# A change to a kernel

A Trainium2 kernel in raw Bass. Each change is traced through the code before it is run; then its result is given, and at the end why.

## The inputs

From the reference program:

~~~python
D_MODEL = 1024
BATCH = 1
SEQ = 256
DEPTH = 2
D_FF = 2816
EPS = 1e-6
FOURIER_GROUPS = 8
FOURIER_GROUP_DIM = 128
FOURIER_WIDTH = FOURIER_GROUPS * FOURIER_GROUP_DIM
DIL_PAIRS = ((128, 1), (512, 4), (2048, 16))
DIL_HEADS_PER_GROUP = 2
DIL_HEAD_DIM = 64
DIL_HEADS = DIL_HEADS_PER_GROUP * len(DIL_PAIRS)
DIL_WIDTH = DIL_HEADS * DIL_HEAD_DIM
DIL_OUT_WIDTH = DIL_HEADS_PER_GROUP * DIL_HEAD_DIM
DIFF_HEADS = 4
DIFF_HEAD_DIM = 64
DIFF_QK_WIDTH = DIFF_HEADS * 2 * DIFF_HEAD_DIM
DIFF_V_DIM = 2 * DIFF_HEAD_DIM
DIFF_V_WIDTH = DIFF_HEADS * DIFF_V_DIM
SUBLN_EPS = 1e-5
Q_BLOCK = 128
IN_WIDTH = FOURIER_WIDTH + 3 * DIL_WIDTH + 2 * DIFF_QK_WIDTH + DIFF_V_WIDTH
N_BRANCHES = 3
NUM_BUCKETS = 32
MAX_DISTANCE = 1024
N_BIAS_HEADS = DIL_HEADS + DIFF_HEADS
NEG_INF = -1e30
DEPTH_2 = 1
MOBA_HEADS = 8
MOBA_HEAD_DIM = 128
MOBA_WIDTH = MOBA_HEADS * MOBA_HEAD_DIM
MOBA_BLOCK = 256
MOBA_TOPK = 3
MOBA_QCHUNK = 32
ROPE_DIM = MOBA_HEAD_DIM // 4
ROPE_THETA = 500000.0
def setup_inputs(seed=0):
    out = dict(first_inputs(seed))
    for name, value in second_inputs(seed + 1).items():
        if name != "x":
            out[name + "_2"] = value
    return out
def setup_inputs(seed=0):
    import zlib
    import numpy as np
    out = dict(_drawn_inputs(seed))
    spreads = {}
    factors = {}
    for name, (base, spread) in spreads.items():
        noise = np.random.default_rng([zlib.crc32(name.encode()), seed]).standard_normal(out[name].shape)
        drawn = base * np.exp(spread * noise) if base else spread * noise
        out[name] = jnp.asarray(drawn.astype(out[name].dtype))
    for name, factor in factors.items():
        out[name] = (out[name] * factor).astype(out[name].dtype)
    return out
~~~

## The kernel

This version passes the check below. Parts that the changes do not touch are left out, as marked.

~~~python
import math
from contextlib import ExitStack
import concourse.bass as bass
from concourse import mybir
import numpy as np
F32 = mybir.dt.float32
U32 = mybir.dt.uint32
I32 = mybir.dt.int32
F32R = mybir.dt.float32r
ALU = mybir.AluOpType
ACT = mybir.ActivationFunctionType
AX = mybir.AxisListType
P = 128
TOK = 256
TT = TOK // P
D = 1024
DC = D // P
# ... lines 18 to 28 left out
DIL_GROUPS, DIL_SLOTS, DH = 3, 2, 64
DIFF_HEADS = 4
BIAS_HEADS = DIL_GROUPS * DIL_SLOTS + DIFF_HEADS
BUCKETS, MAX_DISTANCE = 32, 1024
QK_CHUNKS = 2 * DIL_GROUPS + 2 * DIFF_HEADS
# ... lines 34 to 45 stand in the diff
RANK = 16
ROT = 32
# ... lines 48 to 58 left out
PAIRS = DC // 2
CAP = 64
# ... lines 61 to 63 left out
FFN1, QK0, V10, V20, G0, OUT0, FFN2 = 0, 66, 80, 88, 96, 133, 141
# ... lines 65 to 80 left out
K_ID, K_ONES, K_EPS, KONST = 0, 128, 384, 392
# ... lines 82 to 91 left out
AT_BIAS, AT_RING, AT_UNITS, AT_HS, AT_REST = 4384, 9504, 21792, 29984, 34080
SBUF_BASE, SBUF_FLOATS = 16512, 53208
def build(nc, stream, experts, x_in, konst_in, ada_in, c_in, layer_in, lam_in, cols_in, relb_in, onehot_in, konst1_in,
          konst2_in, norm_in, bias_rows, out):
    with ExitStack() as ctx:
        def sb(name, at, shape, dt=F32):
# ... lines 98 to 101 left out
        def sem(name):
            return ctx.enter_context(nc.semaphore(name))
# ... lines 104 to 119 left out
        hs = sb("hs", AT_HS, [P, DC, 2, TOK], F32R)
# ... lines 121 to 136 left out
        qk = rest("qk", 4096, QK_CHUNKS, TOK)
        vc = rest("vc", 7680, TT, 512)
        vb = rest("vb", 8704, TT, 384)
        a_tok = rest("a_tok", 9472, TT, D)
        S = [rest(f"S{i}", 11520 + 768 * i, 768) for i in range(3)] + [rest("S3", 0, 768)]
        C_MAX, C_SUM, C_REC = (8, 10, 28, 18), (12, 14, 30, 20), (24, 26, 59, 22)
        PT = [rest("PT0", 13824, 768), rest("PT1", 14592, 768), rest("PT2", 1536, 768)]
        oc = rest("oc", 15360, DIFF_HEADS, TOK)
        ocs = rest("ocs", 16384, DIFF_HEADS, 2, TOK, dt=F32R)
        obs = rest("obs", 1024, 2, TOK, dt=F32R)
# ... lines 147 to 228 left out
        rtok = small[:, 16:18]
        osum = small[:, 48:56]
        ps = ctx.enter_context(nc.psum_tensor("ps", [P, 8, 512], F32))
        ident = konst[:, K_ID:K_ID + P]
# ... lines 233 to 240 left out
        before = konst2[:, K2_BEFORE:K2_BEFORE + P]
# ... lines 242 to 252 left out
        def level_banks(v):
            return 0 if v == RAW_LEVEL + 1 else 4 if v == len(LEVELS) else 2 * ((v + 1) % 2)
# ... lines 255 to 261 stand in the diff
        BIAS_BANKS = (5, 3, 4, 7)
        LAST_BANKS = ((6, 7), (2, 5))
# ... lines 264 to 281 left out
        rtok_ready, rtok_taken = sem("rtok_ready"), sem("rtok_taken")
        qk_ready = sem("qk_ready")
        qk_taken, gates_scaled = sem("qk_taken"), sem("gates_scaled")
        gate_ready, gate_moved, up_ready, up_moved = sem("gate_ready"), sem("gate_moved"), sem("up_ready"), sem("up_moved")
# ... lines 286 to 292 stand in the diff
        ob_ready, ob_hi, ob_taken = sem("ob_ready"), sem("ob_hi"), sem("ob_taken")
        oc_ready, oc_taken = sem("oc_ready"), sem("oc_taken")
# ... lines 295 to 497 left out
        def _(a):
            def round_unit(l, k, g=0):
                t, pos = place_of(l, k)
                if pos == 0:
                    a.wait_ge(tile_landed[t % RING], landed_count(t, g))
                behind = 3 if l < LAYERS and FFN2 <= k < FFN2 + 3 else 4
                a.wait_ge(unit_started, l * LU + g * 12 + (k + 6 - behind))
                nc.scalar.activation(u_hi[buffer_of(l, k)][:, :], raw_unit(l, k), ACT.Copy).then_inc(unit_hi, 1)
# ... lines 506 to 522 left out
            def root(q, eps, bank=SSUM):
                a.wait_ge(ssum_ready, q + 1)
                nc.scalar.activation(std[:, 0:TOK], ps[:, bank, 0:TOK], ACT.Sqrt, bias=eps_col[eps],
                                     scale=1.0 / D).then_inc(std_ready, 1)
# ... lines 527 to 590 left out
            def first_unit(k):
                if k > 0:
                    a.wait_ge(tile_landed[0], 16)
                nc.scalar.activation(u_hi[k][:, :], ring[:, 0, k * UNIT:(k + 1) * UNIT], ACT.Copy).then_inc(unit_hi, 1)
            def take_vec(g):
                a.wait_ge(vec_ready, g + 1)
                nc.scalar.activation(vecs[0:BIAS_HEADS, g, :], ps[0:BIAS_HEADS, VEC_BANKS[g], :], ACT.Copy).then_inc(vec_taken, 1)
# ... lines 598 to 607 left out
            for l in range(LAYERS):
                ffn(l, 0)
                round_x(l * 3 + 1, LP_MIX)
                def take_proj(r):
# ... lines 612 to 620 stand in the diff
                        n = 512 - half * P
                        nc.scalar.activation(a_tok[:, t, P + half * 512:P + half * 512 + n], ps[:, SECOND_VALUES[2 * half + t], 0:n],
                                             ACT.Copy, scale=f).then_inc(proj_taken, 1)
                round_unit(l, QK0 + 2)
                for r in range(QK_CHUNKS):
                    round_unit(l, QK0 + r + 3)
                    if r == 1:
                        root(l * 3 + 1, EPS1, FSUM)
                def exps(u):
                    a.wait_ge(max_ready, l * UNITS + u + 1)
                    cm, cs, su = C_MAX[u % 4], C_SUM[u % 4], S[u % 4]
                    if u < DIL_UNITS:
                        nc.scalar.activation(su[:, :], su[:, :], ACT.Exp, bias=small[:, cm:cm + 1], accum_out=small[:, cs:cs + 1]).then_inc(exp_ready, 1)
                    else:
                        for m in range(2):
                            half = su[:, m * TOK:(m + 1) * TOK]
                            e = nc.scalar.activation(half, half, ACT.Exp, bias=small[:, cm + m:cm + m + 1], accum_out=small[:, cs + m:cs + m + 1])
# ... lines 638 to 646 stand in the diff
                        a.wait_ge(lamdot_ready, l + 1)
                        nc.scalar.activation(small[:, 2:4], small[:, 0:2], ACT.Exp).then_inc(lamexp_ready, 1)
                    if c == 2:
                        exps(0)
                    if c == 3:
                        exps(1)
                    if c == 5:
# ... lines 654 to 681 stand in the diff
                    nc.scalar.activation(fsin[:, j % 2, :, 0:P - 1], pq[:, :, COSINES:TOK], ACT.Copy).then_inc(sines_taken, 1)
                def round_four(j):
                    a.wait_ge(four_made, l * (FOURIER_GROUPS // 2) + j + 1)
                    nc.scalar.activation(fours[:, 2 * j:2 * j + 2, 0, :], fraw[:, j % 2, :, :], ACT.Copy).then_inc(four_hi, 1)
                for g in range(FOURIER_GROUPS):
                    a.wait_ge(dft1_ready, l * FOURIER_GROUPS + g + 1)
                    nc.scalar.activation(dft1[:, g % 2, :], ps[:, 4 + g % 2, 0:TOK], ACT.Copy).then_inc(dft1_taken, 1)
                    if g == 0:
                        take_proj(PROJ - 1)
                    if g == 2:
                        a.wait_ge(ossum_ready, l + 1)
                        nc.scalar.activation(osum, osum, ACT.Sqrt, bias=eps_col[SUBLN_EPS], scale=1.0 / P).then_inc(ostd_ready, 1)
# ... lines 694 to 701 left out
                nc.scalar.activation(ocs[:, :, 0, :], ps[:, 0:2, :].rearrange("p a (b c) -> p (a b) c", c=TOK), ACT.Copy, scale=small[:, 6:7]).then_inc(oc_hi, 1)
                def round_merged(m):
                    a.wait_ge(merged_made, l * DC + m + 1)
                    nc.scalar.activation(ms[:, m, 0, :], mraw[:, m % 2, :], ACT.Copy).then_inc(merged_hi, 1)
# ... lines 706 to 762 left out
            def soft_half(i):
                part = gtmp[:, i * 512:(i + 1) * 512]
# ... lines 765 to 767 left out
                nc.scalar.activation(part, part, ACT.Exp, scale=-1.0).then_inc(sp_ready, 1)
            def exps2(u):
                a.wait_ge(max_ready, U0 + u + 1)
                for m, (lo, hi) in enumerate(((0, 128), (128, 384))):
                    cm, cs, part = C_MAX[u % 3] + m, C_SUM[u % 3] + m, mS[u % 3][:, lo:hi]
                    e = nc.scalar.activation(part, part, ACT.Exp, bias=small[:, cm:cm + 1], accum_out=small[:, cs:cs + 1])
                e.then_inc(exp_ready, 1)
            for u in range(HEADS + 3):
# ... lines 776 to 778 left out
                if 2 <= u < HEADS + 2:
                    a.wait_ge(pt_ready, U0 + u - 1)
                    nc.scalar.activation(mPT[:, u % 2, :], ps[:, 4, 0:384], ACT.Copy).then_inc(pt_taken, 1)
                if u >= 3:
                    a.wait_ge(oa_ready, u - 2)
                    nc.scalar.activation(oas[:, u - 3, 0, :], ps[:, 6 + (u - 3) % 2, 0:TOK], ACT.Copy).then_inc(oa_hi, 1)
# ... lines 785 to 792 left out
            def decay(v):
# ... lines 794 to 796 left out
                nc.scalar.activation(expd[:, :], gtmp[:, :], ACT.Exp, scale=1.0 / 16).then_inc(decay_ready, 1)
# ... lines 798 to 805 left out
            round_unit(L, GLA_UNITS[0][0] + 3)
# ... lines 807 to 810 left out
                    if n == 0:
                        decay(v + 1)
# ... lines 813 to 819 stand in the diff
            for i in range(OUTS):
                a.wait_ge(go_ready, i + 1)
                nc.scalar.activation(sq[:, 2 * i:2 * i + 2, :], ps[:, 4 + i, :].rearrange("p (a b) -> p a b", b=TOK), ACT.Square).then_inc(osq_ready, 1)
            def round_merged2(m):
                a.wait_ge(merged_made, L * DC + m + 1)
                nc.scalar.activation(ms2[:, m, 0, :], mraw2[:, m % 2, :], ACT.Copy).then_inc(merged_hi, 1)
# ... lines 826 to 832 left out
            def root_heads(i):
                a.wait_ge(ossum_ready, L + i + 1)
                nc.scalar.activation(std[:, i * 512:(i + 1) * 512], ps[:, i, :], ACT.Sqrt, bias=eps_col[EPS2], scale=1.0 / GLA_DV).then_inc(ostd_ready, 1)
            def round_go(i):
                a.wait_ge(go_made, i + 1)
                nc.scalar.activation(gos[:, 2 * i:2 * i + 2, 0, :], go[:, 2 * i:2 * i + 2, :], ACT.Copy).then_inc(go_hi, 1)
# ... lines 839 to 864 left out
            nc.scalar.activation(rlog[:, :], ps[:, 0, 0:TOK], ACT.Copy).then_inc(route_taken, 1)
# ... lines 866 to 878 left out
            for i, bank in enumerate((0, 7)):
                part = slice(i * CAP, (i + 1) * CAP)
# ... lines 881 to 947 left out
        def _(v):
            step = Steps(v, dve_step)
            L, Q = LAYERS, LAYERS * 3
            def low_unit(l, k, g=0):
                v.wait_ge(unit_hi, unit_count(l, k, g))
                b = buffer_of(l, k)
                nc.vector.tensor_tensor(u_lo[b][:, :], raw_unit(l, k), u_hi[b][:, :].bitcast(F32), ALU.subtract).then_inc(unit_lo, 1)
# ... lines 955 to 1069 left out
            def first_low(k):
                v.wait_ge(unit_hi, k + 1)
                nc.vector.tensor_tensor(u_lo[k][:, :], ring[:, 0, k * UNIT:(k + 1) * UNIT], u_hi[k][:, :].bitcast(F32), ALU.subtract).then_inc(unit_lo, 1)
# ... lines 1073 to 1081 left out
            for l in range(LAYERS):
# ... lines 1083 to 1085 left out
                for r in range(QK_CHUNKS):
# ... lines 1087 to 1098 left out
                    if r == 6:
                        v.wait_ge(rtok_ready, l + 1)
                        nc.vector.tensor_copy(rtok, ps[:, 7, 0:TOK].rearrange("p (a b) -> p a b", b=P)[:, :, 0]).then_inc(rtok_taken, 1)
# ... lines 1102 to 1106 left out
                def set_lambda():
# ... lines 1108 to 1110 left out
                    step(nc.vector.tensor_tensor(small[:, 4:5], small[:, 3:4], small[:, 5:6], ALU.subtract))
                def scores(u):
# ... lines 1113 to 1119 stand in the diff
                        bi = bias[:, head:head + 5:2, qt, :]
# ... lines 1121 to 1127 stand in the diff
                                                   op1=ALU.add).then_inc(scores_made, 1)
                    v.wait_ge(scores_made, l * UNITS + u + 1)
                    c = C_MAX[u % 4]
                    if u < DIL_UNITS:
                        op = nc.vector.tensor_reduce(small[:, c:c + 1], S[u % 4][:, :], AX.X, ALU.max, negate=True)
                    else:
                        op = nc.vector.tensor_reduce(small[:, c:c + 2], dst, AX.X, ALU.max, negate=True)
                    op.then_inc(max_ready, 1)
                def probs(u):
                    v.wait_ge(exp_ready, l * UNITS + u + 1)
                    cs, cr, su = C_SUM[u % 4], C_REC[u % 4], S[u % 4]
                    if u < DIL_UNITS:
                        step(nc.vector.reciprocal(small[:, cr:cr + 1], small[:, cs:cs + 1]))
                        op = nc.vector.tensor_scalar(su[:, :], su[:, :], small[:, cr:cr + 1], None, ALU.mult)
                    else:
                        step(nc.vector.reciprocal(small[:, cr:cr + 2], small[:, cs:cs + 2]))
                        step(nc.vector.tensor_scalar(su[:, TOK:512], su[:, TOK:512], small[:, cr + 1:cr + 2], small[:, 4:5], ALU.mult, ALU.mult))
                        op = nc.vector.scalar_tensor_tensor(out=su[:, 0:TOK], in0=su[:, 0:TOK], scalar=small[:, cr:cr + 1],
                                                            in1=su[:, TOK:512], op0=ALU.mult, op1=ALU.add)
                    op.then_inc(probs_ready, 1)
                for c in range(DC - 1):
                    low_unit(l, V10 + c + 3)
                    if c == 1:
                        v.wait_ge(bias_landed, TT * 16)
                        scores(0)
                    if c == 2:
                        scores(1)
                    if c == 3:
                        probs(0)
                    if c == 4:
                        scores(2)
# ... lines 1159 to 1177 stand in the diff
                    sines, dst = fsin[:, j % 2, :, 0:P - 1], fraw[:, j % 2, :, :]
                    nc.vector.tensor_copy(dst[:, :, 0:COSINES:P], cosines[:, :, 0:COSINES:P])
                    nc.vector.tensor_tensor(dst[:, :, 1:P], cosines[:, :, 1:P], sines, ALU.add)
                    nc.vector.tensor_tensor(dst[:, :, TOK - 1:P:-1], cosines[:, :, 1:P], sines, ALU.subtract).then_inc(four_made, 1)
                def low_four(j):
                    v.wait_ge(four_hi, l * (FOURIER_GROUPS // 2) + j + 1)
                    nc.vector.tensor_tensor(fours[:, 2 * j:2 * j + 2, 1, :], fraw[:, j % 2, :, :], fours[:, 2 * j:2 * j + 2, 0, :].bitcast(F32),
                                            ALU.subtract).then_inc(four_ready, 1)
                for hh in range(DIFF_HEADS):
                    v.wait_ge(oc_taken, l * DIFF_HEADS + hh + 1)
# ... lines 1188 to 1196 left out
                nc.vector.tensor_tensor(heads, heads, osum.unsqueeze(2).to_broadcast([P, 2 * DIFF_HEADS, P]), ALU.mult).then_inc(oc_made, 1)
# ... lines 1198 to 1208 left out
                nc.vector.scalar_tensor_tensor(out=ocs[:, :, 1, :], in0=oc_columns, scalar=small[:, 6:7], in1=ocs[:, :, 0, :].bitcast(F32),
                                               op0=ALU.mult, op1=ALU.subtract).then_inc(yc_ready, 1)
                def low_merged(m):
                    v.wait_ge(merged_hi, l * DC + m + 1)
                    nc.vector.tensor_tensor(ms[:, m, 1, :], mraw[:, m % 2, :], ms[:, m, 0, :].bitcast(F32), ALU.subtract).then_inc(merged_ready, 1)
# ... lines 1214 to 1316 left out
            for u in range(HEADS + 4):
# ... lines 1318 to 1328 left out
                if 1 <= u <= HEADS:
                    w = u - 1
                    cs, cr, su = C_SUM[w % 3], C_REC[w % 3], mS[w % 3]
# ... lines 1332 to 1628 left out
        def _(pe):
# ... lines 1630 to 1641 left out
            def products(dst, hi, lo, x_hi, x_lo, first, last, begin=False):
                mm = mm_(dst, hi, x_hi, start=first, stop=False, skip_group_check=True)
                if begin:
                    mm.then_inc(unit_started, 1)
                mm_(dst, hi, x_lo, start=False, stop=False, skip_group_check=True)
                return mm_(dst, lo, x_hi, start=False, stop=last, skip_group_check=True)
            def unit(l, k, g=0):
                pe.wait_ge(unit_lo, unit_count(l, k, g))
                b = buffer_of(l, k)
                return u_hi[b], u_lo[b]
            def project(l, k, dst, src, g=0, n=DC, h_count=None):
                hi, lo = unit(l, k, g)
# ... lines 1654 to 1659 left out
            def project_wide(l, k, bank, src, g=0, h_count=None):
                hi, lo = unit(l, k, g)
# ... lines 1662 to 1670 left out
            def project_two(l, k, bank, h_count):
                first, second = unit(l, k), unit(l, k + 1)
                for b in range(OUTS):
                    pe.wait_ge(h_ready, h_count + b)
                    for i, (hi, lo) in enumerate((first, second)):
                        for c in (2 * b, 2 * b + 1):
                            cs = slice(c * P, (c + 1) * P)
                            mm = products(ps[:, bank, i * TOK:(i + 1) * TOK], hi[:, cs], lo[:, cs], hs[:, c, 0, :], hs[:, c, 1, :], i == c == 0, c == DC - 1,
                                          begin=c == (0 if i == 0 else DC - 2))
                return mm
            def gate_and_up(l, k, h_count):
                first, second = unit(l, k), unit(l, k + 1)
                for b in range(OUTS):
                    pe.wait_ge(h_ready, h_count + b)
                    for i, (hi, lo) in enumerate((first, second)):
                        for c in (2 * b, 2 * b + 1):
                            cs = slice(c * P, (c + 1) * P)
# ... lines 1688 to 1693 left out
            def project_tok(l, k, c, banks, widths, last, h_count=None):
                hi, lo = unit(l, k)
                if h_count is not None:
                    pe.wait_ge(h2_ready, h_count)
                for half, n in enumerate(widths):
                    cs = slice(half * 512, half * 512 + n)
                    for t in range(TT):
                        ts = slice(t * P, (t + 1) * P)
                        dst = ps[:, banks[2 * half + t], 0:n]
                        mm = mm_(dst, hs[:, c, 0, ts], hi[:, cs], start=c == 0, stop=False, skip_group_check=True)
                        if half == 0 and t == 0:
                            mm.then_inc(unit_started, 1)
                        mm_(dst, hs[:, c, 0, ts], lo[:, cs], start=False, stop=False, skip_group_check=True)
                        mm = mm_(dst, hs[:, c, 1, ts], hi[:, cs], start=False, stop=last, skip_group_check=True)
                        if last:
                            mm.then_inc(proj_ready, 1)
            def ffn(l, f):
# ... lines 1711 to 1718 left out
                def down_bank(i, k, b, g=0, first=False, last=False, begin=False):
                    a = (i - 1) % 4
                    hi, lo = unit(l, k, g)
                    for m in (2 * b, 2 * b + 1):
                        cs = slice(m * P, (m + 1) * P)
# ... lines 1724 to 1781 left out
            for l in range(LAYERS):
                ffn(l, 0)
                project_two(l, QK0, 0, l * 12 + 5).then_inc(qk_ready, 1)
                for r in range(1, QK_CHUNKS // 2):
                    if r >= 4:
                        pe.wait_ge(qk_taken, l * (QK_CHUNKS // 2) + r - 3)
                    project(l, QK0 + 2 * r, ps[:, r % 4, 0:TOK], hs)
                    if r == 1:
                        sum_partitions(l * 3 + 1, FSUM)
                    project(l, QK0 + 2 * r + 1, ps[:, r % 4, TOK:2 * TOK], hs).then_inc(qk_ready, 1)
                    if r == 2:
                        pe.wait_ge(rstd_ready, l * 3 + 2)
                        for t in range(TT):
# ... lines 1795 to 1809 stand in the diff
                    else:
                        pe.wait_ge(scores_made, l * UNITS + DIL_SLOTS)
                    for g in range(DIL_GROUPS):
                        for half in range(DIL_SLOTS):
                            rows = slice(half * DH, (half + 1) * DH)
                            mm = mm_(ps[:, 2 * half + g // 2, g % 2 * TOK:(g % 2 + 1) * TOK], qk[rows, g, qt * P:(qt + 1) * P],
                                     qk[rows, DIL_GROUPS + g, :], start=True, stop=True)
                            if g == DIL_GROUPS - 1:
# ... lines 1818 to 1827 stand in the diff
                    hh, qt = divmod(u - DIL_UNITS, TT)
                    if qt == 0 and hh == 0:
                        pe.wait_ge(ob_taken, l + 1)
                    if qt == 0 and hh >= 1:
                        pe.wait_ge(oc_taken, l * DIFF_HEADS + hh)
                    for i in range(2):
                        mm = mm_(ps[:, 6, qt * P:(qt + 1) * P], PT[u % 3][:, i * P:(i + 1) * P], vc[:, i, hh * P:(hh + 1) * P],
                                 start=i == 0, stop=i == 1)
                    if qt == 1:
                        mm.then_inc(oc_ready, 1)
                def paired_values(qt):
                    pe.wait_ge(pt_taken, l * UNITS + DIL_SLOTS * (qt + 1))
                    for i in range(6):
                        for half in range(DIL_SLOTS):
                            hd = 2 * (i // 2) + half
                            mm = mm_(ps[half * DH:(half + 1) * DH, 6, qt * P:(qt + 1) * P], vb[:, i % 2, hd * DH:(hd + 1) * DH],
# ... lines 1844 to 1872 stand in the diff
                    j, half = divmod(g, 2)
                    if half == 0 and j >= 2:
# ... lines 1875 to 1880 left out
                for g in range(FOURIER_GROUPS):
                    if g >= 2:
                        pe.wait_ge(dft1_taken, l * FOURIER_GROUPS + g - 1)
# ... lines 1884 to 1892 stand in the diff
                    if g >= 1:
                        dft_channels(g - 1)
                    if g == 5:
                        pe.wait_ge(oc_made, l + 1)
                        for i in range(2 * DIFF_HEADS):
                            mm = nc.tensor.transpose(ps[:, i // 4, i % 4 * P:(i % 4 + 1) * P], oc[:, i // 2, i % 2 * P:(i % 2 + 1) * P], ident)
# ... lines 1899 to 1910 left out
                for m in range(DC):
# ... lines 1912 to 1925 left out
                    branch(m, 33, ps[:, b0 + 3, 0:TOK], ocs, DIFF_HEADS).then_inc(ys_ready, 1)
                pe.wait_ge(merged_made, l * DC + DC - 1)
                def out_part(m, part, begin):
                    hi, lo = unit(l, OUT0 + m)
# ... lines 1930 to 1942 left out
                        mm.then_inc(out_ready, 1)
# ... lines 1944 to 1950 stand in the diff
            mm_(ps[:, SSUM, 0:TOK], ones, sqsum[:, :], start=True, stop=True).then_inc(ssum_ready, 1)
            pe.wait_ge(konst2_landed, 16)
# ... lines 1953 to 1971 stand in the diff
            def soft_inputs(i):
                for hh in (2 * i, 2 * i + 1):
                    mm = mm_(ps[:, 5, hh % 2 * TOK:(hh % 2 + 1) * TOK], glaw[:, hh * P:(hh + 1) * P], glow[0:RANK, :], start=True, stop=True)
                mm.then_inc(z_ready, 1)
            for u in range(HEADS + 3):
                if u < HEADS:
                    if u >= 2:
                        pe.wait_ge(scores_made, U0 + u - 1)
# ... lines 1980 to 1982 left out
                    mm_(ps[:, u % 2, 0:P], q[:, 0:P], k[:, 0:P], start=True, stop=True)
# ... lines 1984 to 1990 stand in the diff
                if 2 <= u < HEADS + 2:
                    pe.wait_ge(probs_ready, U0 + u - 1)
                    if u >= 3:
                        pe.wait_ge(pt_taken, U0 + u - 2)
                    for i in range(3):
# ... lines 1996 to 2002 stand in the diff
                    soft_inputs(1)
                if u >= 3:
# ... lines 2005 to 2011 stand in the diff
                    pt = mPT[:, hd % 2, :]
# ... lines 2013 to 2015 left out
            def gate_unit(k):
                if k < GV0:
                    j, half = divmod(k - GR0, 2)
# ... lines 2019 to 2031 stand in the diff
                for t in range(TT):
                    for hh in range(GLA_HEADS):
                        mm = mm_(ps[:, level_banks(v) + t, hh * P:(hh + 1) * P], k[:, hh, t * P:(t + 1) * P], q[:, hh, t * P:(t + 1) * P],
                                 start=True, stop=True)
                    mm.then_inc(lev_ready, 1)
            def gates_and_moba(m, part):
                k, b0 = (SG0 + 3 * m if m < 2 else SG0 + 4 * m) + part, 2 + 2 * (m % 2)
                if part < 2:
                    mm = project(L, k, ps[:, b0, part * TOK:(part + 1) * TOK], hs)
                    if part:
# ... lines 2042 to 2048 stand in the diff
                for k in GLA_UNITS[i]:
# ... lines 2050 to 2052 left out
                if i == 0:
                    for hh in range(GLA_HEADS):
                        mm = mm_(ps[:, 2, hh * P:(hh + 1) * P], k[:, hh, 0:P], q[:, hh, P:TOK], start=True, stop=True)
                    mm.then_inc(lev_ready, 1)
                else:
# ... lines 2058 to 2068 stand in the diff
                o = ps[:, 4 + c // 2, c % 2 * TOK:(c % 2 + 1) * TOK]
                vs = [gv[:, t, c * P:(c + 1) * P] for t in range(TT)]
                mm_(o[:, 0:P], vs[0], acc[:, 0, hh, :], start=True, stop=True)
                mm_(o[:, P:TOK], vs[0], off[:, hh, :], start=True, stop=False)
                mm = mm_(o[:, P:TOK], vs[1], acc[:, 1, hh, :], start=False, stop=True)
                if c % 2:
                    mm.then_inc(go_ready, 1)
            def gla_branch(m, k):
                hi, lo = unit(L, k)
                for c in range(DC):
# ... lines 2079 to 2081 left out
                    mm = products(ps[:, 3 + 2 * (m % 2), TOK:2 * TOK], hi[:, b], lo[:, b], gos[:, c, 0, :], gos[:, c, 1, :], c == 0, c == DC - 1,
                                  begin=c == 0)
                mm.then_inc(ys_ready, 1)
            for hh in range(GLA_HEADS):
                pe.wait_ge(osq_ready, hh + 1)
# ... lines 2087 to 2104 left out
            for m in range(DC):
                hi, lo = unit(L, SOUT0 + m)
# ... lines 2107 to 2140 left out
            def rows(half, bank):
# ... lines 2142 to 2213 left out
            def back(n, t, b, banks=(6, 7)):
# ... lines 2215 to 2219 left out
                for h in range(2):
                    rows = slice(h * CAP, (h + 1) * CAP)
# ... lines 2222 to 2242 left out
            def bias_sums():
# ... lines 2244 to 2247 left out
                for i in range(2 * TT):
                    rows = slice(32 * i, 32 * i + EXPERTS)
# ... lines 2250 to 2313 left out
    half = ROT // 2
# ... lines 2315 to 2332 left out
    half = BUCKETS // 2
# ... lines 2334 to 2415 left out
    for half in range(2):
# ... lines 2417 to 2454 left out
    rows = nc.dram_tensor("bias_rows", (BIAS_HEADS, P, VEC), F32, kind="Internal").ap()
# ... lines 2456 to 2459 left out
~~~

## The check

Each version is built for the chip and then run in the instruction-level simulator with its race detector on. The run must end, and the outputs must be finite and agree with the reference within bounds. A version can fail by a data race, a semaphore race, a deadlock, NaN or inf, wrong values, a read of memory that it has not written, or a refusal by the build. The simulator fills memory that was never written with NaN and refuses most reads of bytes that still belong to an earlier tile.

## Change 1, to the kernel above

~~~diff
--- before.py
+++ after.py
@@ -34,12 +34,11 @@
 UNITS = DIL_SLOTS * TT + DIFF_HEADS * TT
 DIL_UNITS = DIL_SLOTS * TT
 EARLY_LOGITS = (0, 3)
-SPLIT_AT = {3: (2,), 4: (3,), 5: (4,), 6: (5,), 7: (6,), 8: (7,), 9: (8, 9), 10: (10,)}
-VALUES_AT = {4: (0,), 5: (1,), 6: (2,), 7: (3,), 8: (4,), 9: (5, 6), 10: (7,)}
 FOURIER_GROUPS = 8
 MERGE_BLOCKS = 3 * DC + DC + 1 + DIFF_HEADS
 VEC = 2 * TOK
 PROJ = 4 + 4
+TAKEN = PROJ - TT
 OUTS = DC // 2
 HEADS = 8
 GLA_HEADS, GLA_DV = 4, 256
@@ -255,7 +254,7 @@
         def level_mask(i):
             return konst2[:, K2_LEVEL + i * P:K2_LEVEL + (i + 1) * P]
         SSUM, DOWN = 2, 4
-        FIRST_VALUES, SECOND_VALUES = (4, 5, 6, 7), (2, 3, 5, 7)
+        FIRST_VALUES, SECOND_VALUES, PT_BANKS = (4, 5, 6, 7), (2, 3, 5, 7), (0, 2, 4, 4)
         VEC_BANKS = (2, 3, 4, 5)
         FSUM = 7
         SECOND_OUT = (0, 1, 6, 7)
@@ -286,7 +285,7 @@
         gu_scaled, silu_ready, act_ready = sem("gu_scaled"), sem("silu_ready"), sem("act_ready")
         act_made = sem("act_made")
         down_done = sem("down_done")
-        proj_ready, proj_taken = sem("proj_ready"), sem("proj_taken")
+        proj_ready, proj_taken, vc_taken, maps_made = sem("proj_ready"), sem("proj_taken"), sem("vc_taken"), sem("maps_made")
         logits_ready, scores_made, max_ready = sem("logits_ready"), sem("scores_made"), sem("max_ready")
         exp_ready, probs_ready = sem("exp_ready"), sem("probs_ready")
         pt_ready, pt_taken = sem("pt_ready"), sem("pt_taken")
@@ -612,9 +611,7 @@
                     a.wait_ge(proj_ready, l * PROJ + r + 1)
                     half, t = divmod(r % 4, 2)
                     f = rtok[:, t:t + 1]
-                    if r < 2:
-                        nc.scalar.activation(vc[:, t, :], ps[:, 4 + t, :], ACT.Copy, scale=f).then_inc(proj_taken, 1)
-                    elif r < 4:
+                    if r < 4:
                         nc.scalar.activation(vb[:, t, :], ps[:, 6 + t, 0:384], ACT.Copy, scale=f)
                         nc.scalar.activation(a_tok[:, t, 0:P], ps[:, 6 + t, 384:512], ACT.Copy, scale=f).then_inc(proj_taken, 1)
                     else:
@@ -638,9 +635,11 @@
                         e.then_inc(exp_ready, 1)
                 def take_pt(u):
                     a.wait_ge(pt_ready, l * UNITS + u + 1)
-                    n = 768 if u < DIL_UNITS else 256
-                    nc.scalar.activation(PT[u % 3][:, 0:n], ps[:, 4:6, :].rearrange("p a b -> p (a b)")[:, 0:n],
-                                         ACT.Copy).then_inc(pt_taken, 1)
+                    if u < DIL_UNITS:
+                        b = PT_BANKS[u]
+                        nc.scalar.activation(PT[u % 3][:, :], ps[:, b:b + 2, :].rearrange("p a b -> p (a b)")[:, 0:768], ACT.Copy).then_inc(pt_taken, 1)
+                    else:
+                        nc.scalar.activation(PT[u % 3][:, 0:TOK], ps[:, 4, 0:TOK], ACT.Copy).then_inc(pt_taken, 1)
                 for c in range(DC - 1):
                     round_unit(l, V10 + c + 3)
                     if c == 0:
@@ -654,28 +653,51 @@
                         exps(2)
                     if c == 6:
                         exps(3)
+                        take_pt(0)
                 a.wait_ge(bias_landed, TT * 16)
                 a.wait_ge(rtok_taken, l + 1)
-                for r in range(4):
-                    take_proj(r)
-                for u in range(UNITS + 1):
-                    if u < UNITS:
-                        take_pt(u)
-                    if u + 4 < UNITS:
-                        exps(u + 4)
-                    for c in SPLIT_AT.get(u, ()):
-                        round_unit(l, V20 + c)
-                    if u == UNITS - 1:
-                        for r in range(4, PROJ - 1):
-                            take_proj(r)
-                    w = u - 1
-                    if w == DIL_UNITS - 1:
-                        a.wait_ge(ob_ready, l + 1)
-                        nc.scalar.activation(obs[:, 0, :], ps[:, 6, 0:TOK], ACT.Copy).then_inc(ob_hi, 1)
-                    if w >= DIL_UNITS and w % 2 == 1:
-                        hh = (w - DIL_UNITS) // 2
-                        a.wait_ge(oc_ready, l * DIFF_HEADS + hh + 1)
-                        nc.scalar.activation(oc[:, hh, :], ps[:, 6, 0:TOK], ACT.Copy).then_inc(oc_taken, 1)
+                def take_oc(hh):
+                    a.wait_ge(oc_ready, l * DIFF_HEADS + hh + 1)
+                    nc.scalar.activation(oc[:, hh, :], ps[:, 6, 0:TOK], ACT.Copy).then_inc(oc_taken, 1)
+                round_unit(l, V20 + 2)
+                take_proj(2)
+                take_pt(1)
+                take_proj(3)
+                take_pt(2)
+                exps(4)
+                take_pt(3)
+                exps(5)
+                a.wait_ge(ob_ready, l + 1)
+                nc.scalar.activation(obs[:, 0, :], ps[:, 6, 0:TOK], ACT.Copy).then_inc(ob_hi, 1)
+                round_unit(l, V20 + 3)
+                take_pt(4)
+                exps(6)
+                take_pt(5)
+                round_unit(l, V20 + 4)
+                exps(7)
+                take_oc(0)
+                round_unit(l, V20 + 5)
+                take_pt(6)
+                exps(8)
+                take_pt(7)
+                round_unit(l, V20 + 6)
+                exps(9)
+                take_oc(1)
+                take_pt(8)
+                round_unit(l, V20 + 7)
+                exps(10)
+                take_pt(9)
+                exps(11)
+                round_unit(l, V20 + 8)
+                take_oc(2)
+                take_pt(10)
+                round_unit(l, V20 + 9)
+                take_pt(11)
+                take_proj(4)
+                take_proj(5)
+                take_proj(6)
+                take_oc(3)
+                round_unit(l, V20 + 10)
                 def take_sines(j):
                     a.wait_ge(dft2_ready, l * (FOURIER_GROUPS // 2) + j + 1)
                     pq = ps[:, 2 + j % 2, :].rearrange("p (a b) -> p a b", b=TOK)
@@ -813,7 +835,7 @@
             for i in range(4):
                 take_tok(21 + i, 4 + i, gv[:, i % 2, i // 2 * 512:i // 2 * 512 + 512])
             for i in range(OUTS):
-                a.wait_ge(proj_taken, L * PROJ + 18 + i)
+                a.wait_ge(proj_taken, L * TAKEN + 18 + i)
                 nc.scalar.activation(gr[:, 2 * i:2 * i + 2, :], gr[:, 2 * i:2 * i + 2, :], ACT.Silu)
             nc.scalar.activation(small[:, 36:37], one_col, ACT.Sqrt)
             round_unit(L, SG0 + 3)
@@ -1113,7 +1135,7 @@
                     v.wait_ge(logits_ready, l * UNITS + u + 1)
                     if u >= 4:
                         v.wait_ge(pt_ready, l * UNITS + u - 3)
-                    b = 2 * (u % 2) if u < DIL_UNITS + 2 else 0
+                    b = 2 * (u % 2)
                     if u < DIL_UNITS:
                         qt, head = divmod(u, DIL_SLOTS)
                         lo = ps[:, b:b + 2, :].rearrange("p a b -> p (a b)")[:, 0:768].rearrange("p (a b) -> p a b", b=TOK)
@@ -1121,7 +1143,7 @@
                         dst = S[u % 4][:, :].rearrange("p (a b) -> p a b", b=TOK)
                     else:
                         hh, qt = divmod(u - DIL_UNITS, TT)
-                        lo = ps[:, b:b + 2, 0:TOK]
+                        lo = ps[:, u % 2, :].rearrange("p (a b) -> p a b", b=TOK)
                         bi = bias[:, 6 + hh, qt, :].unsqueeze(1).to_broadcast([P, 2, TOK])
                         dst = S[u % 4][:, 0:512].rearrange("p (a b) -> p a b", b=TOK)
                     nc.vector.scalar_tensor_tensor(out=dst, in0=lo, scalar=DH ** -0.5, in1=bi, op0=ALU.mult,
@@ -1159,19 +1181,40 @@
                     if c == 5:
                         scores(3)
                         probs(1)
-                    if c == 6:
-                        probs(2)
+                v.wait_ge(rtok_taken, l + 1)
+                for t in range(TT):
+                    v.wait_ge(proj_ready, l * PROJ + t + 1)
+                    nc.vector.tensor_scalar(vc[:, t, :], ps[:, 4 + t, :], rtok[:, t:t + 1], None, ALU.mult).then_inc(vc_taken, 1)
+                probs(2)
                 set_lambda()
-                for u in range(UNITS):
-                    if u + 4 < UNITS:
-                        scores(u + 4)
-                    if u == DIL_UNITS + 1:
-                        v.wait_ge(ob_hi, l + 1)
-                        nc.vector.tensor_tensor(obs[:, 1, :], ps[:, 6, 0:TOK], obs[:, 0, :].bitcast(F32), ALU.subtract).then_inc(ob_taken, 1)
-                    if u + 3 < UNITS:
-                        probs(u + 3)
-                    for c in SPLIT_AT.get(u, ()):
-                        low_unit(l, V20 + c)
+                scores(4)
+                probs(3)
+                scores(5)
+                low_unit(l, V20 + 2)
+                probs(4)
+                probs(5)
+                v.wait_ge(ob_hi, l + 1)
+                nc.vector.tensor_tensor(obs[:, 1, :], ps[:, 6, 0:TOK], obs[:, 0, :].bitcast(F32), ALU.subtract).then_inc(ob_taken, 1)
+                scores(6)
+                low_unit(l, V20 + 3)
+                scores(7)
+                probs(6)
+                low_unit(l, V20 + 4)
+                probs(7)
+                scores(8)
+                low_unit(l, V20 + 5)
+                scores(9)
+                probs(8)
+                low_unit(l, V20 + 6)
+                probs(9)
+                scores(10)
+                low_unit(l, V20 + 7)
+                scores(11)
+                probs(10)
+                probs(11)
+                low_unit(l, V20 + 8)
+                low_unit(l, V20 + 9)
+                low_unit(l, V20 + 10)
                 def combine_four(j):
                     v.wait_ge(sines_taken, l * (FOURIER_GROUPS // 2) + j + 1)
                     cosines = ps[:, 2 + j % 2, :].rearrange("p (a b) -> p a b", b=TOK)
@@ -1795,15 +1838,19 @@
                             mm = nc.tensor.transpose(ps[:, 7, t * P:(t + 1) * P], rstd[:, t * P:(t + 1) * P], ident)
                         mm.then_inc(rtok_ready, 1)
                 pe.wait_ge(rtok_taken, l + 1)
-                def logits(u):
-                    pe.wait_ge(scores_made, l * UNITS + (u - 1 if u <= DIL_UNITS + 1 else u))
-                    b = 2 if u == DIL_UNITS + 1 else 0
-                    hh, qt = divmod(u - DIL_UNITS, TT)
-                    for m in range(2):
+                def head_logits(hh, part):
+                    if part == 1:
+                        pe.wait_ge(maps_made, (l * DIFF_HEADS + hh + 1) * TT)
+                    elif hh == 0:
+                        pe.wait_ge(pt_taken, l * UNITS + 1)
+                    else:
+                        pe.wait_ge(scores_made, l * UNITS + DIL_UNITS + TT * hh)
+                    for qt in range(TT):
+                        m = qt if part == 0 else 1 - qt
                         rows = slice(m * DH, (m + 1) * DH)
-                        mm = mm_(ps[:, b + m, 0:TOK], qk[rows, 2 * DIL_GROUPS + hh, qt * P:(qt + 1) * P],
+                        mm = mm_(ps[:, qt, m * TOK:(m + 1) * TOK], qk[rows, 2 * DIL_GROUPS + hh, qt * P:(qt + 1) * P],
                                  qk[rows, 2 * DIL_GROUPS + DIFF_HEADS + hh, :], start=True, stop=True)
-                    mm.then_inc(logits_ready, 1)
+                        mm.then_inc(logits_ready if part else maps_made, 1)
                 def paired_logits(qt):
                     if qt == 0:
                         pe.wait_ge(qk_taken, (l + 1) * (QK_CHUNKS // 2))
@@ -1818,10 +1865,15 @@
                                 mm.then_inc(logits_ready, 1)
                 def transposes(u):
                     pe.wait_ge(probs_ready, l * UNITS + u + 1)
-                    if u >= 1:
+                    if u < 2:
+                        pe.wait_ge(scores_made, l * UNITS + u + 3)
+                    elif u == 2:
+                        pe.wait_ge(vc_taken, (l + 1) * TT)
+                    else:
                         pe.wait_ge(pt_taken, l * UNITS + u)
                     for i in range(6 if u < DIL_UNITS else 2):
-                        mm = nc.tensor.transpose(ps[:, 4 + i // 4, i % 4 * P:(i % 4 + 1) * P], S[u % 4][:, i * P:(i + 1) * P], ident)
+                        b = PT_BANKS[u] if u < DIL_UNITS else 4
+                        mm = nc.tensor.transpose(ps[:, b + i // 4, i % 4 * P:(i % 4 + 1) * P], S[u % 4][:, i * P:(i + 1) * P], ident)
                     mm.then_inc(pt_ready, 1)
                 def weighted_values(u):
                     pe.wait_ge(pt_taken, l * UNITS + u + 1)
@@ -1844,29 +1896,71 @@
                                      PT[(DIL_SLOTS * qt + half) % 3][:, i * P:(i + 1) * P], start=i == 0, stop=i == 5)
                     if qt == TT - 1:
                         mm.then_inc(ob_ready, 1)
+                def second_values(c, half, tiles=range(TT)):
+                    hi, lo = unit(l, V20 + c)
+                    n = (512, 384)[half]
+                    cs = slice(half * 512, half * 512 + n)
+                    for t in tiles:
+                        ts = slice(t * P, (t + 1) * P)
+                        mm = products(ps[:, SECOND_VALUES[2 * half + t], 0:n], hs[:, c, 0, ts], hs[:, c, 1, ts], hi[:, cs], lo[:, cs], c == 0, c == DC - 1,
+                                      begin=half == 0 and t == 0)
+                        if c == DC - 1:
+                            mm.then_inc(proj_ready, 1)
                 for c in range(DC):
                     project_tok(l, V10 + c, c, FIRST_VALUES, (512, 512), c == DC - 1)
                     if c in EARLY_LOGITS:
                         paired_logits(EARLY_LOGITS.index(c))
-                pe.wait_ge(proj_taken, l * PROJ + 2)
-                logits(DIL_UNITS)
-                for u in range(UNITS + 1):
-                    if u < UNITS:
-                        transposes(u)
-                    if u == 0:
-                        logits(DIL_UNITS + 1)
-                    if u == 1:
-                        pe.wait_ge(proj_taken, l * PROJ + 4)
-                    if u in (2, 4):
-                        paired_values(u // 2 - 1)
-                    if u == 4:
-                        pe.wait_ge(scores_made, l * UNITS + DIL_UNITS + 2)
-                    for c in VALUES_AT.get(u, ()):
-                        project_tok(l, V20 + c, c, SECOND_VALUES, (512, 384), c == DC - 1)
-                    if u >= 2 and u + DIL_UNITS < UNITS:
-                        logits(u + DIL_UNITS)
-                    if u > DIL_UNITS:
-                        weighted_values(u - 1)
+                    if c == DC - 2:
+                        transposes(0)
+                head_logits(0, 0)
+                transposes(1)
+                head_logits(0, 1)
+                transposes(2)
+                pe.wait_ge(pt_taken, l * UNITS + 2)
+                second_values(0, 0)
+                pe.wait_ge(proj_taken, l * TAKEN + 2)
+                paired_values(0)
+                transposes(3)
+                second_values(0, 1, (1,))
+                pe.wait_ge(pt_taken, l * UNITS + DIL_UNITS)
+                second_values(0, 1, (0,))
+                head_logits(1, 0)
+                paired_values(1)
+                head_logits(1, 1)
+                second_values(1, 0)
+                second_values(1, 1)
+                transposes(4)
+                second_values(2, 0)
+                transposes(5)
+                second_values(2, 1)
+                head_logits(2, 0)
+                weighted_values(4)
+                head_logits(2, 1)
+                second_values(3, 0)
+                weighted_values(5)
+                second_values(3, 1)
+                transposes(6)
+                second_values(4, 0)
+                transposes(7)
+                second_values(4, 1)
+                head_logits(3, 0)
+                weighted_values(6)
+                head_logits(3, 1)
+                second_values(5, 0)
+                weighted_values(7)
+                second_values(5, 1)
+                transposes(8)
+                second_values(6, 0)
+                transposes(9)
+                second_values(6, 1)
+                weighted_values(8)
+                second_values(7, 0)
+                weighted_values(9)
+                transposes(10)
+                second_values(7, 1)
+                transposes(11)
+                weighted_values(10)
+                weighted_values(11)
                 pe.wait_ge(konst1_landed, 16)
                 def dft_channels(g):
                     pe.wait_ge(dft1_taken, l * FOURIER_GROUPS + g + 1)
@@ -1884,9 +1978,9 @@
                     if g == 0:
                         pe.wait_ge(pt_taken, l * UNITS + UNITS)
                     if g == 1:
-                        pe.wait_ge(proj_taken, l * PROJ + PROJ - 1)
+                        pe.wait_ge(proj_taken, (l + 1) * TAKEN - 1)
                     if g == 5:
-                        pe.wait_ge(proj_taken, l * PROJ + PROJ)
+                        pe.wait_ge(proj_taken, (l + 1) * TAKEN)
                     for t in range(TT):
                         mm = mm_(ps[:, 4 + g % 2, 0:TOK], a_tok[:, t, g * P:(g + 1) * P], dseq[:, t, :], start=t == 0, stop=t == TT - 1)
                     mm.then_inc(dft1_ready, 1)
@@ -1944,7 +2038,7 @@
                 ffn(l, 1)
             L, Q = LAYERS, LAYERS * 3
             sums(Q)
-            R0 = L * PROJ
+            R0, T0 = L * PROJ, L * TAKEN
             for c in range(DC):
                 project_tok(L, c, c, FIRST_VALUES, (512, 512), c == DC - 1, h_count=c + 1)
             pe.wait_ge(sqsum_ready, Q)
@@ -1953,19 +2047,19 @@
             def turn_quad(i):
                 if i >= 2:
                     pe.wait_ge(roped, i - 1)
-                pe.wait_ge(proj_taken, R0 + 6 + 2 * i)
+                pe.wait_ge(proj_taken, T0 + 6 + 2 * i)
                 for s in range(ROPE_QUARTERS):
                     rows = slice(s * ROT, (s + 1) * ROT)
                     mm = mm_(ps[rows, 4 + i % 2, 0:TOK], rotT[rows, :], mqk[rows, ROPE_QUARTERS * i + s, :], start=True, stop=True)
                 mm.then_inc(rot_ready, 1)
             for p in range(8):
                 if p >= 4:
-                    pe.wait_ge(proj_taken, R0 + 4 + p - 3)
+                    pe.wait_ge(proj_taken, T0 + 4 + p - 3)
                 project(L, MQK0 + 2 * p, ps[:, p % 4, 0:TOK], hs)
                 project(L, MQK0 + 2 * p + 1, ps[:, p % 4, TOK:2 * TOK], hs).then_inc(proj_ready, 1)
                 if p in (2, 4, 6):
                     turn_quad(p // 2 - 1)
-            pe.wait_ge(proj_taken, R0 + 4 + 7)
+            pe.wait_ge(proj_taken, T0 + 4 + 7)
             project(L, LOW0, ps[:, 6, 0:TOK], hs).then_inc(proj_ready, 1)
             turn_quad(3)
             U0 = L * UNITS
@@ -1984,7 +2078,7 @@
                     mm_(ps[:, u % 2, P:3 * P], q[:, P:TOK], k, start=True, stop=True).then_inc(logits_ready, 1)
                     j, half = divmod(u, 2)
                     if half == 0:
-                        pe.wait_ge(proj_taken, R0 + (11, 12, 14, 15)[j])
+                        pe.wait_ge(proj_taken, T0 + (11, 12, 14, 15)[j])
                     mm = project(L, GQK0 + u, ps[:, 2 + j % 2, half * TOK:(half + 1) * TOK], hs)
                     if half:
                         mm.then_inc(proj_ready, 1)
@@ -1996,7 +2090,7 @@
                         mm = nc.tensor.transpose(ps[:, 4, i * P:(i + 1) * P], mS[(u - 2) % 3][:, i * P:(i + 1) * P], ident)
                     mm.then_inc(pt_ready, 1)
                 if u == 4:
-                    pe.wait_ge(proj_taken, R0 + 13)
+                    pe.wait_ge(proj_taken, T0 + 13)
                     soft_inputs(0)
                 if u == 6:
                     pe.wait_ge(zb_ready, 1)
@@ -2005,7 +2099,7 @@
                     hd = u - 3
                     pe.wait_ge(pt_taken, U0 + hd + 1)
                     if hd == 0:
-                        pe.wait_ge(proj_taken, R0 + 13)
+                        pe.wait_ge(proj_taken, T0 + 13)
                     if hd >= 2:
                         pe.wait_ge(oa_taken, hd - 1)
                     vs = [mv[:, t, hd * P:(hd + 1) * P] for t in range(TT)]
@@ -2019,13 +2113,13 @@
                     if half == 0 and j == 1:
                         pe.wait_ge(zb_ready, 2)
                     if half == 0 and j >= 2:
-                        pe.wait_ge(proj_taken, R0 + 17 + j - 1)
+                        pe.wait_ge(proj_taken, T0 + 17 + j - 1)
                     mm = project(L, k, ps[:, 4 + j % 2, half * TOK:(half + 1) * TOK], hs)
                     if half:
                         mm.then_inc(proj_ready, 1)
                 else:
                     if k == GV0:
-                        pe.wait_ge(proj_taken, R0 + 21)
+                        pe.wait_ge(proj_taken, T0 + 21)
                         pe.wait_ge(oa_taken, HEADS)
                     project_tok(L, k, k - GV0, FIRST_VALUES, (512, 512), k == GV0 + DC - 1)
             def level(v, q, k):
@@ -2042,7 +2136,7 @@
                         mm.then_inc(gates_ready, 1)
                 else:
                     project(L, k, ps[:, b0 + 1, 0:TOK], oas)
-            pe.wait_ge(proj_taken, R0 + 17)
+            pe.wait_ge(proj_taken, T0 + 17)
             level(RAW_LEVEL + 1, gqk[:, 0:GLA_HEADS, :], gqk[:, GLA_HEADS:, :])
             gate_unit(GR0)
             for i in range(len(LEVELS) + 1):
@@ -2058,11 +2152,11 @@
                     if i < len(LEVELS):
                         pe.wait_ge(lev_taken, i + 1 if i < 3 else level_count(i - 2))
                     else:
-                        pe.wait_ge(proj_taken, R0 + 23)
+                        pe.wait_ge(proj_taken, T0 + 23)
                     level(i, q, k)
             pe.wait_ge(lev_taken, level_count(len(LEVELS) - 2))
             gates_and_moba(0, 0)
-            pe.wait_ge(proj_taken, R0 + 25)
+            pe.wait_ge(proj_taken, T0 + 25)
             pe.wait_ge(lev_taken, level_count(len(LEVELS)))
             for c in range(DC):
                 hh = c // 2
~~~

### Trace

1. Hunks in order.
- Constants: `SPLIT_AT` and `VALUES_AT` go; `TAKEN = 6`; `PT_BANKS = (0, 2, 4, 4)`; new semaphores `vc_taken`, `maps_made`.
- ACT `take_proj`: the `vc` branch goes. `take_pt` reads banks b, b+1 for u<4, else bank 4.
- ACT schedule is unrolled, with `take_pt(0)` moved into c==6. Later `proj_taken` waits are rebased to `TAKEN`.
- DVE `scores`: u≥4 reads bank u%2. DVE now writes `vc` from banks 4, 5. Schedule unrolled.
- PE: `head_logits` (banks 0, 1), new waits in `transposes`, `second_values` (banks 2, 3, 5, 7), schedule unrolled, `R0` becomes `T0`.

2. Counts per layer, l=0. `proj_ready` is 4 from `project_tok` plus 4 from `second_values(7, ·)`, in bank order 2, 3, 5, 7, matching `take_proj(4..7)`. `proj_taken` is incremented for r=2..7, six times, equal to `TAKEN`. Wait 2 means `vb` is complete and banks 6, 7 are free. Wait 5 covers r=6 (bank 5, before g=1) and wait 6 covers r=7. `logits_ready` is 4+8=12. `unit_started` is incremented once per V20 unit (`half == 0 and t == 0`). `maps_made` is 2 per head, and the wait is (hh+1)·2. All agree.

3. Operands of `second_values`. `products(dst, hs0, hs1, hi, lo)` gives hs0·hi, hs0·lo, hs1·hi, the same three terms as `project_tok`. Each bank has its own `start` at c==0.

4. `head_logits` values. Part 0 writes (bank 0, m0) and (bank 1, m1); part 1 writes (bank 0, m1) and (bank 1, m0). `scores(u)` reads bank u%2 = qt as [P, 2, 256]. The Trainium skill, "PSUM — Partial Sum Buffer", says a first matmul clears bits and not data, so the other half survives. It also says different row tiles must not write one bank at once; the `maps_made` wait separates them.

5. Banks 0 to 3, early.
- `transposes(0)` writes 0, 1 after `scores_made≥3`; `scores(2)` is the last reader.
- `head_logits(0,0)` waits `pt_taken≥1`.
- `transposes(1)` writes 2, 3 after `scores_made≥4`.
- `second_values(0,0)` writes 2, 3 after `pt_taken≥2`.
- `head_logits(hh≥1)` waits 4+2hh: 6, 8, 10, covering both previous readers.

6. Banks 4 to 7.
- `transposes(2)` waits `vc_taken≥2`. `transposes(3)` waits `pt_taken≥3`.
- `second_values` first writes bank 7 after `proj_taken≥2`, bank 5 after `pt_taken≥4`.
- Bank 6: `paired_values(0)` follows `proj_taken≥2`; `weighted_values(4)` waits `ob_taken`; the later heads wait `oc_taken`.
- While DVE reads 4, 5 for `vc`, ACT reads 6, 7, 2, 3, which are different banks. `take_pt(2)` follows `transposes(2)`.
- PE reads `vc` in `weighted_values(4)`, after its own `vc_taken` wait.

7. Can `transposes(0)` inside the value loop deadlock? At c=6 PE needs `probs(0)` (DVE c==3) and `scores(2)` (DVE c==4). DVE needs `unit_hi` for V10+7, issued at ACT c=4, which needs `unit_started ≥ V10+7+6−4`. This wait has the passing code's offset. `scores(2)` needs `paired_logits(1)` at PE c=3. If unit k were counted as k+1 starts, the wait would need V10+8 started before V10+7 was split, which the passing code could not survive; the prologue's offset to that count is left out. The spacing in the passing loop, rounding V10+c+3 at step c, fits a ring of buffers in which unit k needs unit k−3 or so started. On that reading everything needed precedes PE c=6. ACT `take_pt(0)` at c==6 waits for `pt_ready` 1, and PE c=7 needs only unit V10+7, split earlier.

8. V20 units. V10+8=V20, so ACT c=5, 6 round V20 and V20+1. `round_unit(V20+2)` needs about V10+7 started, which holds. For later units, with k needing k−3 started:
- ACT `round(+3)` follows `ob_ready`. DVE `low(+3)` follows `scores(6)`. PE uses unit 3 after `head_logits(2,·)`, which needs `scores(7)`, after `low(+3)`.
- `round(+4)` follows `take_pt(5)`; PE has started unit 2 by `transposes(5)`.
- `round(+5)` follows `take_oc(0)`, after `weighted_values(5)`, unit 3 started.
- `round(+6)` follows `take_pt(7)`, unit 4 started. `round(+7)` follows `take_pt(8)`, unit 5 started.
- `round(+8)` follows `take_pt(9)`, unit 6 started. `round(+9)` follows `take_pt(10)`, unit 7 started.
- `round(+10)` comes with unit 7 the last started before the DFT. This needs k−3, as in the old code, where `SPLIT_AT[10]` also rounded unit 10 with 7 the last.

9. Split units and buffer reuse. A unit's buffer is freed by a later unit's start. `second_values(c,1)` is always issued before `second_values(c+1,0)`, and matmuls complete in order by the Trainium skill, "TensorE: Matmul & The Clock Gate". No half is read after release.

10. Deadlock walk of the unrolled part.
- DVE: `vc`, probs 2, scores 4 (needs `logits` 5, `pt_ready` 1), probs 3, scores 5 (`pt_ready` 2).
- PE `transposes(2)` needs only `vc` and probs 2. `transposes(3)` needs probs 3.
- ACT `take_pt(2)`, exps 4, `take_pt(3)`, exps 5. PE `paired_values(0)` needs `proj_taken` 2, issued before `take_pt(2)`.
- `head_logits(1,0)` needs scores 5, done. `paired_values(1)` gives `ob_ready`.
- DVE low(+2), probs 4, 5, `ob_hi`, scores 6.
- PE `transposes(6)` needs probs 6: exps 6 follows `take_pt(4)`, available. `weighted_values(6)` needs `oc_taken` 1, available.
- PE unit 7 needs DVE low(+7), after scores 10, after `head_logits(3,1)`. `take_pt(11)` precedes `take_proj(4..6)`, all produced. No cycle.

11. `PT` slots, u%3. `take_pt(3)` writes PT0, read by `paired_values(0)`; `transposes(3)` is issued after it, so `pt_ready` 4 orders it. `take_pt(4)` (PT1) and (5) (PT2) follow `paired_values(1)`, which reads PT2 and PT0. `take_pt(6)` PT0 is likewise later. `take_pt(7)` PT1 follows `weighted_values(4)`; 8 follows w5; 9 follows w6; 10 follows w7; 11 (PT2) follows w8. All are ordered through PE.

12. `S` slots. `scores(u)` waits `pt_ready ≥ u−3`, the transpose of u−4. `probs(4)` uses `small[:, 4:5]` after `set_lambda()`.

13. Moved accesses and aliases. `take_pt(0)` now writes PT0 (13824) earlier, after `pt_ready` 1, thus after PE's earlier work; other aliases of that region are left out. Does ACT `take_pt(1)` on banks 2, 3 meet DVE? `scores(3)` finished before `transposes(1)`. DVE reads `rtok` after its own `rtok_taken` wait. The `vc` write follows `proj_ready`, so it is after all earlier PE reads. `obs` (1024 to 1536) does not meet S3 (0 to 768) or PT2 (1536).

14. Semaphore ambiguity. `proj_taken` now has only ACT increments in this section, `vc_taken` only DVE, `maps_made` only PE. Waits on `proj_taken` in left-out lines cannot be checked; every printed one is rebased.

15. Weighing. No printed line gives a certain fault. The riskiest new access is part 1 of `head_logits`, a different row tile into banks 0, 1, closed by `pe.wait_ge(maps_made, ...)`. Next is `transposes(2)` into banks 4, 5, closed by `vc_taken`. Residual risk lies in the unit offset and left-out aliases. The forecast is a pass.

Verdict before the run: it passes the check (chance of passing: 77 in 100).

### Result

The version passed the check. It also gave the right result on a Trainium2 chip.

## Why change 1 passed

A near version failed with a data race:

~~~text
PsumBankConflict: PSUM bank conflict (core 0): PE WRITE(ps) and the earlier PE WRITE(ps) both use PSUM bank 0, partitions 0-31, and nothing orders them: the earlier instruction is PE instruction #1720 and engine PE is only synchronized with PE instructions through #1701. PSUM collision: two Tensor Engine matmuls from different row tiles (stationary operands at SBUF partitions 0 and 64, tiling mode 64x128) write the same PSUM bank quadrant (partitions 0-127 and 0-127) without ordering. The PE array runs different row tiles of one tiling mode concurrently; on trn2 this is NRT error 1004 (PSUM_COLLISION) at 4 or more fp32 columns per matmul and silently wrong sums at 1-2 columns.
[cut]
~~~

From that version to this one (the hunks that bear on the fault; 3 others are left out):

~~~diff
--- before.py
+++ after.py
@@ -286,5 +286,5 @@
         act_made = sem("act_made")
         down_done = sem("down_done")
-        proj_ready, proj_taken, vc_taken = sem("proj_ready"), sem("proj_taken"), sem("vc_taken")
+        proj_ready, proj_taken, vc_taken, maps_made = sem("proj_ready"), sem("proj_taken"), sem("vc_taken"), sem("maps_made")
         logits_ready, scores_made, max_ready = sem("logits_ready"), sem("scores_made"), sem("max_ready")
         exp_ready, probs_ready = sem("exp_ready"), sem("probs_ready")
@@ -1839,15 +1839,17 @@
                         mm.then_inc(rtok_ready, 1)
                 pe.wait_ge(rtok_taken, l + 1)
-                def head_logits(hh):
-                    if hh == 0:
+                def head_logits(hh, part):
+                    if part == 1:
+                        pe.wait_ge(maps_made, (l * DIFF_HEADS + hh + 1) * TT)
+                    elif hh == 0:
                         pe.wait_ge(pt_taken, l * UNITS + 1)
                     else:
                         pe.wait_ge(scores_made, l * UNITS + DIL_UNITS + TT * hh)
-                    for qt, m in ((0, 0), (1, 1), (0, 1), (1, 0)):
+                    for qt in range(TT):
+                        m = qt if part == 0 else 1 - qt
                         rows = slice(m * DH, (m + 1) * DH)
                         mm = mm_(ps[:, qt, m * TOK:(m + 1) * TOK], qk[rows, 2 * DIL_GROUPS + hh, qt * P:(qt + 1) * P],
                                  qk[rows, 2 * DIL_GROUPS + DIFF_HEADS + hh, :], start=True, stop=True)
-                        if m != qt:
-                            mm.then_inc(logits_ready, 1)
+                        mm.then_inc(logits_ready if part else maps_made, 1)
                 def paired_logits(qt):
                     if qt == 0:
@@ -1911,6 +1913,7 @@
                     if c == DC - 2:
                         transposes(0)
+                head_logits(0, 0)
                 transposes(1)
-                head_logits(0)
+                head_logits(0, 1)
                 transposes(2)
                 pe.wait_ge(pt_taken, l * UNITS + 2)
~~~

The most exposed place is `head_logits`. The kernel before the change gave each map its own bank (`ps[:, b + m, 0:TOK]`), and `paired_logits` still separates its halves by bank (`2 * half + g // 2`). The new layout `ps[:, qt, m * TOK:(m + 1) * TOK]` puts both maps of a query tile in one bank, with `rows` starting at partition 0 for m=0 and 64 for m=1, which are two row tiles.

The deciding rule comes from the Trainium skill, "PSUM — Partial Sum Buffer", and the message agrees with it: different row tiles must not write one bank at once, even on disjoint columns, and software has to order them.

The near version issued `((0, 0), (1, 1), (0, 1), (1, 0))` with no wait in between. The message names bank 0 and partitions 0 and 64, so the pair #1720 belongs to is likely (0, 0) and (0, 1). That version on a chip: not run.

Here part 0 writes banks 0 and 1, one row tile each, and both matmuls increment `maps_made`. Part 1 begins with `pe.wait_ge(maps_made, (l * DIFF_HEADS + hh + 1) * TT)`, which is 2, 4, 6, 8 for l=0, so both writes have completed. The next head's part 0 waits for `scores_made` 6, 8, 10, which follows part 1.

The trace in hindsight. Step 4 decided it: "the `maps_made` wait separates them", with the count of 2 per head from step 2. Step 15 ranked that access first, and the near version's message confirms the ranking.

Steps 7 to 9 rested on a guess, the left-out offset of `unit_started` ("unit k−3 or so started") and the left-out `buffer_of`. Step 13 rested on left-out aliases of PT0, and step 14 could not check the left-out lines for `proj_taken` waits. The run ended, the race detector reported nothing, and the chip gave the right result. That settles these doubts for this version, though the k−3 figure itself remains unshown.

To carry over. When a change packs the outputs of matmuls of one tiling mode whose operands start at different partitions (here 0 and 64) into one PSUM bank quadrant, check that a wait that shows the earlier matmul complete (here on `maps_made`), or an explicit drain, stands on PE before the later one. Issue order and disjoint columns do not separate row tiles.
